# A change to a kernel

A Trainium2 kernel in Tile. Each change is traced through the code before it is run; then its result is given, and at the end why.

## The inputs

From the reference program:

~~~python
D_MODEL = 2048
BATCH = 1
SEQ = 256
DEPTH = 2
GRID_W = 64
CTX_LEN = 256
ROPE_THETA = 10000.0
NORM_EPS = 1e-6
Q_BLOCK = 128
A_HEADS = 4
A_KV_HEADS = 2
A_HEAD_DIM = 128
A_WIDTH = A_HEADS * A_HEAD_DIM
A_KV_WIDTH = A_KV_HEADS * A_HEAD_DIM
LRU_WIDTH = 512
LRU_BLOCKS = 4
LRU_CONV = 4
LRU_C = 8.0
DN_HEADS = 4
DN_HEAD_DIM = 128
DN_WIDTH = DN_HEADS * DN_HEAD_DIM
DN_CONV = 4
DN_CHUNK = 64
MLA_HEADS = 4
MLA_Q_RANK = 384
MLA_KV_RANK = 256
MLA_NOPE = 128
MLA_ROPE = 64
MLA_V = 128
MLA_WIDTH = MLA_HEADS * MLA_V
MIX_WIDTH = A_WIDTH + LRU_WIDTH + DN_WIDTH + MLA_WIDTH
IN_SPLITS = (
    A_WIDTH, A_KV_WIDTH, A_KV_WIDTH, A_WIDTH,
    LRU_WIDTH, LRU_WIDTH,
    3 * DN_WIDTH, DN_WIDTH, 4 * DN_HEADS,
    MLA_Q_RANK, MLA_KV_RANK, MLA_ROPE, MLA_WIDTH,
)
IN_WIDTH = sum(IN_SPLITS)
kernel_name = 'hybrid_parallel_heads_dit_block'
~~~

The reference program's inputs, by name, type and shape:

~~~text
x: float32 [1, 256, 2048]
c: float32 [1, 2048]
ctx: float32 [1, 256, 2048]
c_ctx: float32 [2048]
norm_w: float32 [2, 2048]
w_ada: float32 [2, 2048, 6144]
b_ada: float32 [2, 6144]
w_in: float32 [2, 2048, 5840]
w_out: float32 [2, 2048, 2048]
attn_q_norm: float32 [2, 128]
attn_k_norm: float32 [2, 128]
lru_conv_w: float32 [2, 4, 512]
lru_conv_b: float32 [2, 512]
lru_w_a: float32 [2, 2, 4, 128, 128]
lru_b_a: float32 [2, 2, 512]
lru_w_x: float32 [2, 2, 4, 128, 128]
lru_b_x: float32 [2, 2, 512]
lru_lambda: float32 [2, 2, 512]
dn_conv_w: float32 [2, 4, 1536]
dn_a_log: float32 [2, 2, 4]
dn_dt_bias: float32 [2, 2, 4]
dn_norm_w: float32 [2, 128]
mla_q_norm: float32 [2, 384]
mla_kv_norm: float32 [2, 256]
mla_w_uq: float32 [2, 384, 768]
mla_w_ukv: float32 [2, 256, 1024]
mla_q_qk_norm: float32 [2, 192]
mla_k_qk_norm: float32 [2, 192]
~~~

## The kernel

This version passes the check below. Parts that the changes do not touch are left out, as marked.

~~~python
from contextlib import ExitStack
import numpy as np
import concourse.bass as bass
import concourse.tile as tile
from concourse import mybir
from concourse._compat import with_exitstack
F32 = mybir.dt.float32
F32R = mybir.dt.float32r
BF16 = mybir.dt.bfloat16
AF = mybir.ActivationFunctionType
ALU = mybir.AluOpType
AX = mybir.AxisListType
PSUM = bass.MemoryType.PSUM
LAYERS = 2
DM = 2048
KT = 16
T = 512
TC = 256
EPS = 1e-6
TILES = (
    [f"cq{h}" for h in range(4)] + [f"ck{h}" for h in range(4)] + [f"cv{h}" for h in range(4)]
    + [f"zc{h}" for h in range(4)] + [f"zd{h}" for h in range(4)] + [f"za{h}" for h in range(4)]
# ... lines 23 to 26 left out
TIDX = {n: i for i, n in enumerate(TILES)}
# ... lines 28 to 30 left out
PRM = {}
_n = 0
for _name, _w in (("b_ada", 48), ("norm_w", 16), ("qn_a", 1), ("kn_a", 1), ("lru_cw", 16), ("lru_cb", 4),
                  ("lru_ba", 8), ("lru_bx", 8), ("lru_lam", 8), ("dn_cw", 48), ("dn_nw", 1), ("mq", 3),
                  ("mkv", 2), ("mqn", 1), ("mqr", 1), ("mkn", 1), ("mkr", 1)):
    PRM[_name] = (_n, _n + _w)
    _n += _w
NPRM = _n
CST = {}
_n = 0
for _name, _w in (("ident", 128), ("triF", 128), ("triB", 128), ("sL", 128), ("sU", 128), ("ones", 32),
                  ("permA", 128), ("permD", 128), ("halves", 32)):
    CST[_name] = (_n, _n + _w)
    _n += _w
NCST = _n
def constants():
    f = np.float32
    c = np.zeros((128, NCST), f)
    def put(name, a):
        s, e = CST[name]
        c[: a.shape[0], s:e] = a.reshape(a.shape[0], -1)
# ... lines 52 to 59 left out
    for s in (32, 64):
        same = (i // s) == (j // s)
        ms.append((same & np.where((i // s) % 2 == 0, j <= i, j >= i)).astype(f))
        mo.append(((i // (2 * s) == j // (2 * s)) & ~same).astype(f))
    put("ones", np.ones((128, 32), f))
    def partner(d, half):
        blk = d // (2 * half)
        r = d % (2 * half)
        return blk * 2 * half + (r + half) % (2 * half)
# ... lines 69 to 84 left out
    rows, cols = (t // 64).astype(f), (t % 64).astype(f)
    def tables(dim, reps):
# ... lines 87 to 97 left out
        return np.tile(cs, (reps, 1)), np.tile(sn, (reps, 1))
    rope = np.stack([np.concatenate(tables(128, 1), 1), np.concatenate(tables(64, 2), 1)])
    return c, np.concatenate(ms + mo, 1), s4, rope
class Flow:
    def __init__(self):
        self.clock, self.count = 0.0, 0
        self.tasks, self.done = [], set()
    def spawn(self, gen, delay=0.0):
        self.count += 1
        self.tasks.append([self.clock + delay, self.count, gen, None])
    def mark(self, event):
        self.done.add(event)
    def ready(self):
        for t in self.tasks:
            if t[3] is not None and t[3] in self.done:
                t[0], t[3] = self.clock, None
        return sorted((t for t in self.tasks if t[3] is None), key=lambda t: t[:2])
    def advance(self, t):
        try:
            y = next(t[2])
        except StopIteration:
            self.tasks.remove(t)
            return
        if isinstance(y, str):
            t[3] = y
        else:
            t[0] = self.clock + y
    def run(self, main):
        wait, live = None, True
        while live or self.tasks:
            q = self.ready()
            if q and q[0][0] <= self.clock:
                self.advance(q[0])
                continue
            if wait in self.done:
                wait = None
            if live and wait is None:
                try:
                    wait = next(main)
                except StopIteration:
                    live = False
                continue
            assert q, (wait, [t[3] for t in self.tasks])
            self.clock = q[0][0]
class Block:
    def __init__(self, ctx, tc, io):
        self.tc, self.nc, self.io = tc, tc.nc, io
        self.flow = Flow()
        self.last_pe = self.last_load = self.last_pool = None
        self.sb = ctx.enter_context(tc.tile_pool(name="sb", bufs=1))
        self.ps = ctx.enter_context(tc.tile_pool(name="ps", bufs=1, space=PSUM))
        self.setup()
    BUFS = {
# ... lines 151 to 153 left out
    PBUFS = {"gm": 2, "px": 6}
    def st(self, shape, tag, dtype=F32, name=None):
        return self.sb.tile(shape, dtype, tag=tag, name=name or tag, bufs=self.BUFS.get(tag, 1))
    def pt(self, shape, tag="px"):
        return self.ps.tile(shape, F32, tag=tag, name=tag, bufs=self.PBUFS[tag])
    def one(self, shape, name, dtype=F32):
        return self.sb.tile(shape, dtype, tag=name, name=name, bufs=1)
    def in_order(self, ins, us):
        self.flow.clock += us
        if self.last_pe is not None:
            self.behind(ins.ins, self.last_pe, "TensorE order")
        self.last_pe = ins.ins.name
    def mm(self, out, lhsT, rhs, start=True, stop=True, us=None):
        n = 1
        for s in rhs.shape[1:]:
            n *= s
        passes = 1 if rhs.dtype == F32R else 4
        self.in_order(self.nc.tensor.matmul(out, lhsT=lhsT, rhs=rhs, start=start, stop=stop),
                      us or max(n, 128) * passes / 2400.0)
    def tr(self, out, in_, b=0):
        n = in_.shape[0]
        self.in_order(self.nc.tensor.transpose(out, in_, self.c["ident"][b:b + n, b:b + n]), 0.107)
    def act(self, out, in_, func=AF.Identity, scale=1.0, bias=0.0, **kw):
        if func == AF.Identity and isinstance(bias, float) and bias == 0.0 and isinstance(scale, float):
            func = AF.Copy
        self.nc.scalar.activation(out=out, in_=in_, func=func, scale=scale, bias=bias, **kw)
    def tt(self, out, a, b, op, eng=None):
        i = (eng or self.nc.vector).tensor_tensor(out=out, in0=a, in1=b, op=op)
        if eng is self.nc.gpsimd:
            self.pool(i)
    def stt(self, out, in0, scalar, in1, op0, op1):
        self.nc.vector.scalar_tensor_tensor(out=out, in0=in0, scalar=scalar, in1=in1, op0=op0, op1=op1)
    def ts(self, out, in0, s1, s2, op0, op1=None, eng=None):
        if op1 is None:
            i = (eng or self.nc.vector).tensor_scalar(out=out, in0=in0, scalar1=s1, scalar2=None, op0=op0)
        else:
            i = (eng or self.nc.vector).tensor_scalar(out=out, in0=in0, scalar1=s1, scalar2=s2, op0=op0, op1=op1)
        if eng is self.nc.gpsimd:
            self.pool(i)
    def load(self, out, in_):
        i = self.nc.sync.dma_start(out=out, in_=in_).ins
        if self.last_load is not None:
            self.behind(i, self.last_load, "load order")
        self.last_load = i.name
    def behind(self, i, name, why):
        self.tc.add_manual_dep(i, name, mybir.DependencyInfo(
            mybir.DependencyClass.NoSync, mybir.DependencyReason.DATA), reason=why)
    def pool(self, ins):
        if self.last_pool is not None:
            self.behind(ins.ins, self.last_pool, "Pool order")
        self.last_pool = ins.ins.name
    def hp(self):
        return self.tc.high_priority()
    def rsqrt(self, t, n):
        self.pool(self.nc.gpsimd.tensor_tensor(out=t, in0=t, in1=self.mhalf[:, :n], op=ALU.pow))
    def setup(self):
        nc, io = self.nc, self.io
# ... lines 211 to 220 left out
        self.prm = []
# ... lines 222 to 230 left out
        self.act(th, cc, AF.Tanh, scale=0.5)
        self.stt(th, th, 1.0, cc, ALU.add, ALU.mult)
        sil = self.one([128, 32], "csil")
        self.ts(sil, th, 0.5, None, ALU.mult)
        self.csil = sil.rearrange("p (v k) -> p v k", v=2)
        self.arow = self.one([128, 128], "arow")
        nc.vector.memset(self.arow, 0.0)
        self.mod = [self.one([128, 48, 2], f"mod{l}") for l in range(LAYERS)]
        self.modA = [self.one([128, 16, 2], f"modA{l}") for l in range(LAYERS)]
        self.sp = []
    def softplus(self, x, n, w):
        a, b, z, q = (w[:, i * n:i * n + n] for i in range(4))
        self.act(a, x, AF.Abs)
        self.act(a, a, AF.Exp, scale=-1.0)
        self.ts(b, a, 2.0, None, ALU.add)
        self.nc.vector.reciprocal(out=b, in_=b)
# ... lines 247 to 249 left out
        for k in range(17, 1, -2):
            self.stt(q, q, 1.0 / k, b, ALU.add, ALU.mult)
        self.stt(q, q, 1.0, z, ALU.add, ALU.mult)
        self.ts(a, x, 0.0, None, ALU.max)
        self.stt(q, q, 2.0, a, ALU.mult, ALU.add)
        return q
    def split(self, raw, hi, lo, eng=None):
        self.act(hi, raw)
        self.tt(lo, raw, hi.bitcast(F32), ALU.subtract, eng)
    def unit_list(self):
        io, out = self.io, []
        for l in range(LAYERS):
            for u in range(4):
                out += [io["w_in"][l, TIDX[name], u] for name in self.FIRST]
            for name in self.ORDER:
                out += [io["w_in"][l, TIDX[name], u] for u in range(4)]
            out += [io["w_out"][l, f, u] for f in range(KT) for u in range(4)]
        return iter(out)
    def weights(self):
        while len(self.ahead) < 3:
            src = next(self.units, None)
            if src is None:
                break
            with self.hp():
                raw = self.st([128, 512], "raw")
                self.load(raw, src)
                hi = self.st([128, 512], "hi", F32R)
                lo = self.st([128, 512], "lo", F32R)
                self.nunit += 1
                self.split(raw, hi, lo, self.nc.gpsimd if self.nunit % self.POOL == 0 else None)
            self.ahead.append((hi, lo))
        return self.ahead.pop(0)
    def mac(self, ps, hi, lo, kk, c):
        a, b = self.hs[kk]
        w = slice((kk % 4) * 128, (kk % 4) * 128 + 128)
        self.mm(ps[:, c], hi[:, w], a[:, c], start=(kk == 0), stop=False)
        self.mm(ps[:, c], hi[:, w], b[:, c], start=False, stop=False)
        self.mm(ps[:, c], lo[:, w], a[:, c], start=False, stop=(kk == KT - 1))
    def gemm(self, t0):
        ps = self.pt([128, T], "gm")
        for u in range(4):
            hi, lo = self.weights()
            for kk in range(4 * u, 4 * u + 4):
                self.mac(ps, hi, lo, kk, slice(t0, T))
                yield
        return ps
    def gemm_multi(self, names):
        pss = [self.pt([128, T]) for g in names]
        for u in range(4):
            yield f"h{u}"
            for name, ps in zip(names, pss):
                hi, lo = self.weights()
                for kk in range(4 * u, 4 * u + 4):
                    self.mac(ps, hi, lo, kk, slice(0, T))
                    yield
            self.flow.mark(f"m{u}")
        return pss
    def ada_pe(self, l, ch):
        ps = self.pt([128, 128], "gm")
        for k in range(KT):
            with self.hp():
                raw = self.st([128, 512], "r2" if k % 2 else "c2", name="araw")
                self.load(raw, self.io["w_ada"][l, ch, k])
            for j in range(4):
                self.mm(ps[32 * j:32 * j + 2, :], self.csil[:, :, k], raw[:, 128 * j:128 * j + 128],
                        start=(k == 0), stop=(k == KT - 1), us=0.07)
            yield 0.45
        for j in range(4):
            self.act(self.arow[32 * j:32 * j + 2, :], ps[32 * j:32 * j + 2, :])
        yield 1.5
        pb = self.pt([128, 128], "gm")
        self.tr(pb, self.arow)
        self.ada_fin(l, ch * 4, pb.rearrange("p (j r) -> p j r", j=4)[:, :, 0:2])
    def ada_fin(self, l, c0, pb):
        n, w = pb.shape[1:]
        bias = self.prm[l][0]["b_ada"][:, c0:c0 + n].unsqueeze(2).to_broadcast([128, n, w])
        self.tt(self.mod[l][:, c0:c0 + n, 0:w], pb, bias, ALU.add)
    def mod_a(self, l, j):
        s = slice(4 * j, 4 * j + 4)
        nw = self.prm[l][0]["norm_w"][:, s].unsqueeze(2).to_broadcast([128, 4, 2])
        self.ts(self.modA[l][:, s, :], self.mod[l][:, 16 + 4 * j:20 + 4 * j, :], 1.0, None, ALU.add)
        self.tt(self.modA[l][:, s, :], self.modA[l][:, s, :], nw, ALU.mult)
    def ada_bg(self, items):
        for n, (l, ch, w) in enumerate(items):
            nv = 2 if l == 0 or ch < 8 else 1
            c0 = ch * 4 + 2 * w
            pe = n % 4 in self.on_pe
            acc = [] if pe else [self.st([128, 256], "aacc") for _ in range(nv)]
            for k in range(KT):
                raw = self.st([128, 256], "araw")
                i = self.nc.sync.dma_start(out=raw, in_=self.io["w_ada"][l, ch, k, :, w * 256:w * 256 + 256])
                if k == 0:
                    self.behind(i.ins, self.last_load, "load order")
                acc.append(raw)
                if pe:
                    if k % 2:
                        yield 3.0
                        if k == 1:
                            ps = self.pt([128, 128])
                        for j in range(4):
                            self.mm(ps[32 * j:32 * j + 2, :], self.csil[:, :, k - 1 + j // 2],
                                    acc[k - 1 + j // 2][:, 128 * (j % 2):128 * (j % 2) + 128],
                                    start=(k == 1), stop=(k == KT - 1), us=0.07)
                    continue
                with self.tc.high_priority(-100):
                    for v in range(nv):
                        s = self.csil[:, v, k:k + 1]
                        if k == 0:
                            self.ts(acc[v], raw, s, None, ALU.mult)
                        else:
                            self.stt(acc[v], raw, s, acc[v], ALU.mult, ALU.add)
                if k % 2:
                    yield self.pace
            if pe:
                for j in range(4):
                    self.act(self.arow[32 * j:32 * j + 2, :], ps[32 * j:32 * j + 2, :])
                yield 1.5
                pb = self.pt([128, 128])
                self.tr(pb, self.arow)
                pb = pb.rearrange("p (k i r) -> p k i r", k=2, i=2)
                self.ada_fin(l, c0, pb[:, 0, :, 0:nv])
                m = self.mod[l][:, c0:c0 + 2, 0:nv]
                self.tt(m, pb[:, 1, :, 0:nv], m, ALU.add)
            else:
                yield 4.0
                pb = yield from self.colsum([a[:, 128 * i:128 * i + 128] for a in acc[:nv] for i in range(2)])
                self.ada_fin(l, c0, pb.rearrange("p (v i) r -> p i v r", i=2)[:, 0:2, 0:nv, 0])
            self.flow.mark(f"ada{l}.{ch}.{w}")
    on_pe = ()
    def colsum(self, parts, lhsT=None, j0=0):
        p = self.pt([128, 128])
        for j, x in enumerate(parts, j0):
            k = x.shape[0]
            self.mm(p[32 * j:32 * j + 32, :], (self.c["ones"] if lhsT is None else lhsT)[0:k, :], x, us=0.07)
        return (yield from self.turn(p, j0, len(parts)))
    def turn(self, p, j0, n):
        r = slice(32 * j0, 32 * (j0 + n))
        row = self.st([128, 128], "sr", name="sr")
        self.act(row[r, :], p[r, :])
        yield 1.0
        q = self.pt([128, 128])
        self.tr(q[:, r], row[r, :], 32 * j0)
        return q.rearrange("p (j r) -> p j r", j=4)
    def ssq(self, sq, tiles=range(4), kp=slice(0, 128), lhsT=None):
        return (yield from self.colsum([sq[kp, self.tok(t)] for t in tiles], lhsT, tiles[0]))
    def rows(self, r, n):
        R = self.st([128, 4, 2 * n], "sm", F32R, name="R")
        self.nc.vector.tensor_copy(out=R[:, :, 0:n], in_=r)
        self.tt(R[:, :, n:2 * n], r, R[:, :, 0:n].bitcast(F32), ALU.subtract)
        yield 1.0
        p = self.pt([128, T])
        for t in range(4):
            self.tr(p[0:2 * n, t * 128:t * 128 + 128], R[:, t, :].bitcast(F32))
        RT = self.st([4, T], "sq", F32R, name="RT")
        self.act(RT[0:2 * n, :], p[0:2 * n, :])
        yield 1.5
        return RT
    def bc(self, RT, n, i):
        p = self.pt([128, T])
        self.mm(p, self.sel[0:2 * n, i, :], RT[0:2 * n, :])
        return p
    def sq_add(self, k, x, us=0.7):
        if k == 0:
            self.sqsum = self.pt([128, 128])
        t = self.st([128, T], "t2", name="sqx")
        self.act(t, x, AF.Square)
        yield us
        for j in range(4):
            self.mm(self.sqsum[32 * j:32 * j + 32, :], self.c["ones"], t[:, self.tok(j)], start=(k == 0),
                    stop=(k == KT - 1), us=0.07)
    def rstd(self):
        pb = yield from self.turn(self.sqsum, 0, 4)
        r = self.st([128, 4, 1], "sm", name="rx")
        self.ts(r, pb[:, :, 0:1], 1.0 / DM, EPS, ALU.mult, ALU.add)
        self.rsqrt(r.rearrange("p a b -> p (a b)"), 4)
        yield 2.0
        RT = yield from self.rows(r.to_broadcast([128, 4, 2]), 2)
        p = self.bc(RT, 2, 0)
        self.rbc = self.st([128, T], "oo", name="rbc")
        self.act(self.rbc, p)
    def make_h(self, l, k):
        hi = self.st([128, T], "h", F32R, name="hhi")
        lo = self.st([128, T], "h", F32R, name="hlo")
        u = self.xk[k]
        for half, v in ((0, 1), (1, 0)):
            c = slice(half * TC, half * TC + TC)
            a, b = self.modA[l][:, k, v:v + 1], self.mod[l][:, k, v:v + 1]
            if k % 2:
                self.ts(u[:, c], u[:, c], a, b, ALU.mult, ALU.add)
            else:
                self.act(u[:, c], u[:, c], AF.Identity, scale=a, bias=b)
        self.split(u, hi, lo)
        self.hs.append((hi, lo))
    def start0(self):
        self.xk = []
        for k in range(KT):
            with self.hp():
                x = self.st([128, T], "q2" if k < 12 else "y", name="xk")
                self.load(x, self.io["xT"][k])
            self.xk.append(x)
        self.flow.spawn(self.norm0())
        for u in range(4):
            for ch in (u, 4 + u):
                yield from self.ada_pe(0, ch)
            self.flow.spawn(self.quarter0(u))
    def norm0(self):
        for k in range(KT):
            yield from self.sq_add(k, self.xk[k])
        yield from self.rstd()
        for k in range(KT):
            self.tt(self.xk[k], self.xk[k], self.rbc, ALU.mult, self.nc.gpsimd if k % 2 else None)
        self.flow.mark("x")
    def quarter0(self, u):
        self.mod_a(0, u)
        yield "x"
        for k in range(4 * u, 4 * u + 4):
            self.make_h(0, k)
        yield 10.0
        self.flow.mark(f"h{u}")
    def start1(self):
        yield 2.0
        yield from self.rstd()
        self.xk = []
        for u in range(4):
            for k in range(4 * u, 4 * u + 4):
                x = self.st([128, T], "y", name="xk")
                self.nc.sync.dma_start(out=x, in_=self.xsrc[k])
                self.xk.append(x)
                self.tt(x, x, self.rbc, ALU.mult)
                self.make_h(1, k)
            self.flow.mark(f"h{u}")
    def conv(self, ps, w, bias, t0, tag="t2"):
        n = (T - t0) // TC
        acc = self.st([128, T], tag, name="cacc")
        self.act(acc[:, t0:], ps[:, t0:], AF.Identity, scale=w[2], bias=bias)
        a = acc[:, t0:].rearrange("p (b t) -> p b t", b=n)
        p = ps[:, t0:].rearrange("p (b t) -> p b t", b=n)
        for j, d, s in ((0, slice(2, 256), slice(0, 254)), (1, slice(1, 256), slice(0, 255)),
                        (3, slice(0, 255), slice(1, 256))):
            self.stt(a[:, :, d], p[:, :, s], w[j], a[:, :, d], ALU.mult, ALU.add)
        return acc
    def gate(self, ps):
        t0 = self.t0
        th = self.st([128, T], "t2", name="zt")
        self.act(th[:, t0:], ps[:, t0:], AF.Tanh, scale=0.5)
        return th
    def z_tile(self, g, h, ps):
        t0 = self.t0
        y = self.st([128, T], "y", name=f"y{g}{h}")
        th = self.gate(ps)
        self.stt(y[:, t0:], th[:, t0:], 1.0, ps[:, t0:], ALU.add, ALU.mult)
        self.y[g, h] = y
        self.flow.mark(f"z{g}{h}")
        return
        yield
    def zb_tile(self, n, ps):
        t0 = self.t0
        th = self.gate(ps)
        self.stt(th[:, t0:], th[:, t0:], 1.0, ps[:, t0:], ALU.add, ALU.mult)
        y = self.y["b", n]
        self.stt(y[:, t0:], th[:, t0:], 0.5, y[:, t0:], ALU.mult, ALU.mult)
        return
        yield
    def y_mul(self, g, h, o, c):
        y = self.y[g, h]
        self.stt(y[:, c], o, 0.5, y[:, c], ALU.mult, ALU.mult)
    def y_spill(self, g, h):
        i = 4 * "cda".index(g) + h
        self.nc.sync.dma_start(out=self.yd[i][:, self.t0:], in_=self.y[g, h][:, self.t0:])
    def c_gates(self, u):
        nc = self.nc
        pb = self.pt([128, 4, 128])
# ... lines 522 to 524 left out
        row = self.prm[self.l][1]
        def sm(name):
            return self.one([128, 4, 2, 4], "g_" + name)
        w = self.st([128, TC], "ct", name="gw")
# ... lines 529 to 555 left out
        G, EG, ED, EL, NB = sm("G"), sm("EG"), sm("ED"), sm("EL"), sm("NB")
# ... lines 557 to 564 left out
        DB = self.one([128, 4, 4], "g_DB")
# ... lines 566 to 569 left out
        self.act(u, ps, AF.Identity, scale=self.prm[self.l][0]["mkr"])
        sq = self.st([128, T], "sq", name="sq")
# ... lines 572 to 586 left out
        pb = yield from self.ssq(sq, kp=slice(0, 64))
# ... lines 588 to 595 left out
        acc = self.conv(ps, [cw[:, 4 * i + j:4 * i + j + 1] for j in range(4)], 0.0, t0)
# ... lines 597 to 601 left out
        sq = self.st([128, T], "sq", name="csq")
# ... lines 603 to 605 left out
    def c_keys(self, pss):
# ... lines 607 to 614 left out
        for p in range(2):
            r = rk[:, 2 * p:2 * p + 2, :]
            yield 2.5
            RT = yield from self.rows(r.rearrange("p h t -> p t h"), 2)
# ... lines 619 to 628 left out
    def cq_tile(self, h, ps):
        tl = slice(self.qt[0], 4)
        q = self.cq[h] = self.st([128, T], "q2", name=f"cq{h}")
        pb = yield from self.c_tile("q", h, ps, q)
        self.ts(self.vq[:, tl, h:h + 1], pb[:, tl, 0:1], 128 * EPS, 512 * EPS * EPS, ALU.mult, ALU.add)
        self.flow.mark(f"cq{h}")
    def cv_tile(self, h, ps):
        v = self.cv[h] = self.st([128, T], "q2", name=f"cv{h}")
        yield from self.c_tile("v", h, ps, v)
        if h == 3:
            yield 4.0
        self.flow.mark(f"cv{h}")
    def tok(self, t):
        return slice(t * 128, t * 128 + 128)
    def b4(self, m):
        return m.unsqueeze(1).to_broadcast([128, 4, 128])
    def c_lower(self):
        nc, gg = self.nc, self.gg
        C = self.st([128, 2, 4, 4, 32], "p4", name="C")
        self.E, self.LLT = [], []
        for t in range(4):
            tok = self.tok(t)
            GT = self.st([128, 2, 4, 128], "p4", name="GT")
# ... lines 652 to 654 left out
            B = self.st([128, 4, 128], "e", name="B")
# ... lines 656 to 663 left out
            E = self.st([128, 4, 128], "c2", name="E")
# ... lines 665 to 674 left out
            LLT = self.st([128, 4, 128], "r2", name="LLT")
# ... lines 676 to 687 left out
    def c_sub(self):
        nc = self.nc
        L = self.st([128, 32, 32], "p4", name="Ls")
        X = self.st([128, 32, 32], "p4", name="Xs")
        self.pool(nc.gpsimd.dma_start(out=L, in_=self.ls.rearrange("s (b r) c -> (s b) r c", b=4)))
        eng = nc.gpsimd
# ... lines 694 to 711 left out
    def c_at(self, t):
        pq = self.pt([128, 4, 128])
        pe = self.pt([128, 4, 128])
        tok = self.tok(t)
        for h in range(4):
            self.mm(pq[:, h, :], self.ck[h][:, tok], self.cq[h][:, tok])
        for h in range(4):
            self.tr(pe[:, h, :], self.E[t][:, h, :])
        A = self.E[t]
        self.act(A, pe)
        self.tt(A, A, pq, ALU.mult)
    def c_level(self, t):
        nc = self.nc
        b4 = self.b4
        FG = self.st([128, 8, 128], "p4", name="FG")
# ... lines 727 to 732 left out
        FF = self.st([128, 8, 128], "p4", name="FF")
# ... lines 734 to 738 left out
        F, FT = FF[:, 0:4, :], FF[:, 4:8, :]
        LLT = self.LLT[t]
        for lev in range(2):
# ... lines 742 to 744 left out
            Z, YT = FG[:, 0:4, :], FG[:, 4:8, :]
# ... lines 746 to 748 left out
            P = self.st([128, 4, 128], "r2", name="P")
# ... lines 750 to 761 left out
            else:
                for h in range(4):
                    self.mm(py[:, h, :], P[:, h, :], YT[:, h, :])
                X = self.st([128, 4, 128], "c2", name="XT")
                self.tt(X, FT, py, ALU.add)
        self.XT.append(X)
    def c_bk(self, t):
        gg = self.gg
        tok = self.tok(t)
        out = [self.st([128, 8, 128], "p4", name="bk") for _ in range(2)]
        for c, g, s in ((self.cv, "bh", slice(0, 4)), (self.ck, "ED", slice(4, 8))):
            p = self.pt([128, 4, 128])
            for h in range(4):
                self.tr(p[:, h, :], c[h][:, tok])
            for d in range(2):
                self.tt(out[d][:, s, :], p, gg[g][:, t, d, :].unsqueeze(2).to_broadcast([128, 4, 128]), ALU.mult)
        self.bk[t] = out
# ... lines 779 to 797 left out
    def c_lane(self, d):
        s = None
        for si, t in enumerate(((0, 1, 2, 3), (1, 0, 3, 2))[d]):
            if si == 2:
                self.flow.mark(f"half{d}")
                yield "lat"
            s = yield from self.c_step(d, t, si, s)
# ... lines 805 to 808 left out
        tok = self.tok(t)
# ... lines 810 to 867 left out
        sq = self.st([128, 128], "rt", name="osq")
# ... lines 869 to 879 left out
        self.act(o, po, AF.Identity, scale=self.prm[self.l][0]["dn_nw"])
# ... lines 881 to 888 left out
        n, S = len(chains), {}
# ... lines 890 to 903 left out
    def a_score(self, c):
        nk, rs = c["nk"], c["rs"]()
        S = self.pt([128, T])
# ... lines 907 to 912 left out
        P = self.st([128, T], "e", name="P")
        self.act(P[:, :nk], S[:, :nk], AF.Exp, scale=rs, bias=m[:, 1:2], accum_out=m[:, 2:3])
        self.nc.vector.reciprocal(out=m[:, 3:4], in_=m[:, 2:3])
        self.ts(P[:, :nk], P[:, :nk], m[:, 3:4], None, ALU.mult)
        return P
    def a_turn(self, c, P):
        nt = c["nk"] // 128
        pt = self.pt([128, 4, 128])
        for i in range(nt):
            self.tr(pt[:, i, :], P[:, i * 128:i * 128 + 128])
        PT = self.st([128, 4, 128], "r2", name="PT")
        self.act(PT[:, :nt, :], pt[:, :nt, :])
        return PT
    def a_out(self, c, PT):
        nt = c["nk"] // 128
        po = self.pt([128, 128])
        for i in range(nt):
            self.mm(po, c["v"](i), PT[:, i, :], start=(i == 0), stop=(i == nt - 1))
        g, h, t = c["to"]
        self.y_mul(g, h, po, self.tok(t))
        if t == 3:
            self.y_spill(g, h)
            self.flow.mark(f"{g}{h}")
    def rope_tab(self, i):
        t = self.st([128, 2, TC], "oo", name="rope")
        self.nc.sync.dma_start(out=t, in_=self.io["rope"][i].rearrange("p (a t) -> p a t", a=2))
        return t
    def rope(self, x, perm, tab):
        lat = x[:, TC:T]
        pp = self.pt([128, TC])
        self.mm(pp, self.c[perm], lat)
        t = self.st([128, TC], "rt")
        self.tt(t, pp, tab[:, 1, :], ALU.mult)
        self.tt(lat, lat, tab[:, 0, :], ALU.mult)
        self.tt(lat, lat, t, ALU.add)
    def ak_tile(self, g, ps):
        prm = self.prm[self.l][0]
# ... lines 950 to 957 left out
        self.act(k, ps, AF.Identity, scale=prm["kn_a"])
        sq = self.st([128, T], "sq", name="sq")
# ... lines 960 to 962 left out
        pb = yield from self.ssq(sq)
        self.ts(rk[:, :, g:g + 1], pb[:, :, 0:1], 1.0 / 128, EPS, ALU.mult, ALU.add)
        self.rope(k, "permA", self.atab)
        if g == 1:
            self.rsqrt(rk.rearrange("p t g -> p (t g)"), 8)
            yield 3.5
            RT = yield from self.rows(rk, 2)
# ... lines 970 to 974 left out
    def av_tile(self, g, ps):
        u = self.st([128, T], "sq", name="vu")
        self.act(u, ps)
        yield 1.5
        pt = self.pt([128, 4, 128])
        for t in range(4):
            self.tr(pt[:, t, :], u[:, t * 128:t * 128 + 128])
        self.act(self.aV[:, :, g, :], pt)
        self.flow.mark(f"av{g}")
# ... lines 984 to 988 left out
        sq = self.st([128, T], "sq", name="sq")
        self.act(sq[:, t0:], ps[:, t0:], AF.Square)
        yield 2.0
        pb = yield from self.ssq(sq, qt)
# ... lines 993 to 997 left out
    def a_chains(self):
        out = []
        for h in range(4):
            g = h // 2
            for t in self.qt:
                out.append(dict(
                    nk=TC if t < 2 else T, rs=lambda h=h, t=t: self.ars[:, h, t:t + 1],
                    qk=lambda h=h, g=g, t=t: [(self.aQ[h][:, self.tok(t)], self.aK[g])],
                    v=lambda i, g=g: self.aV[:, i, g, :], to=("a", h, t),
                    after=("ak", "av1", f"aq{h}", f"za{h}")))
        return out
    def dkv_tile(self, i, ps):
# ... lines 1010 to 1018 left out
        sq = self.st([128, T], "t2", name="sq")
# ... lines 1020 to 1023 left out
        pb = yield from self.ssq(self.dsk)
# ... lines 1025 to 1027 left out
        RT = yield from self.rows(sk.to_broadcast([128, 4, 2]), 2)
# ... lines 1029 to 1042 left out
        sq = self.st([128, T], "t2", name="sq")
# ... lines 1044 to 1049 left out
        pb = yield from self.ssq(self.dsq, self.qt)
        self.ts(self.dvq[:, tl], pb[:, tl, 0:1], 192 * EPS / 384, 192 * EPS * EPS, ALU.mult, ALU.add)
        self.flow.mark("dq")
    def d_group(self):
        yield "scan"
        yield "dkv"
        yield "dq"
        self.dtab = self.rope_tab(1)
        self.dp = {}
        for p in range(2):
            yield from self.d_pair(p)
            self.flow.mark(f"dp{p}")
    def d_weights(self, p):
        nc, l = self.nc, self.l
        prm = self.prm[l][0]
# ... lines 1065 to 1076 left out
    def d_pair(self, p):
        prm = self.prm[self.l][0]
# ... lines 1079 to 1082 left out
        KN = [self.st([128, T], "q2", name="KN") for _ in range(2)]
        KR = self.st([128, T], "c2", name="KR")
        V = self.st([128, 4, 2, 128], "p4", name="dV")
# ... lines 1086 to 1112 left out
        QN = [self.st([128, T], "q2", name="QN") for _ in range(2)]
        QR = self.st([128, T], "c2", name="QR")
# ... lines 1115 to 1137 left out
        RT = yield from self.rows(rk, 2)
# ... lines 1139 to 1145 left out
    def d_chains(self):
        out = []
        for h in range(4):
            p, hh = divmod(h, 2)
            r = slice(64 * hh, 64 * hh + 64)
            for t in self.qt:
                def qk(p=p, hh=hh, r=r, t=t):
                    KN, KR, QN, QR = self.dp[p][0:4]
                    return [(QN[hh][:, self.tok(t)], KN[hh]), (QR[r, self.tok(t)], KR[r, :])]
# ... lines 1155 to 1160 left out
        prm = self.prm[self.l][0]
# ... lines 1162 to 1173 left out
    def bx_tile(self, n, ps):
        nc, t0 = self.nc, self.t0
        prm = self.prm[self.l][0]
# ... lines 1177 to 1182 left out
        xs = self.conv(ps, [cw[:, 4 * n + j:4 * n + j + 1] for j in range(4)], prm["lru_cb"][:, n:n + 1], 0, "r2")
# ... lines 1184 to 1222 left out
        self.tt(y[:, t0:], hs[0][:, t0:], hs[1][:, t0:], ALU.add)
        self.y["b", n] = y
        self.flow.mark(f"b{n}")
    POOL = 1000
    FIRST = ["krab"] + [f"ck{h}" for h in range(4)] + ["ak0"]
    ORDER = (["ak1", "av0", "av1", "aq0", "za0", "aq1", "za1", "aq2", "za2", "aq3", "za3"]
             + [f"cq{h}" for h in range(4)] + [f"cv{h}" for h in range(4)] + [f"zc{h}" for h in range(4)]
             + ["dkv0", "dkv1", "dq0", "dq1", "dq2", "zd0", "zd1", "bx0", "bx1", "zd2", "zd3", "bx2", "bx3"]
             + [f"zb{h}" for h in range(4)])
    AFTER = {"cq2": "a1", "cv0": "a3", "zc0": "a1", "zc2": "a3", "dkv0": "half0", "dq0": "lat", "zd2": "scan",
             "bx0": "scan", "bx2": "d1", "zb0": "b3"}
    def layer(self, l):
        nc, flow = self.nc, self.flow
        self.l = l
        self.qt = [0, 1, 2, 3] if l < LAYERS - 1 else [2, 3]
        self.t0 = 0 if l < LAYERS - 1 else TC
        self.yd = self.tc.dram_tile([12, 128, T], F32, name=f"yd{l}")
        self.hs, self.y, self.cq, self.cv = [], {}, {}, {}
        self.vq = self.one([128, 4, 4], "vq")
        flow.done = {e for e in flow.done if e.startswith("ada")}
        flow.spawn(self.start0() if l == 0 else self.start1())
        pss = yield from self.gemm_multi(self.FIRST)
        if l == 0:
            self.pace = 2.8
            flow.spawn(self.ada_bg([(0, ch, w) for ch in range(8, 12) for w in range(2)]
                                   + [(1, 4 * a + j, w) for j in range(4) for a in range(2) for w in range(2)]))
        else:
            self.pace = 4.0
            flow.spawn(self.ada_bg([(1, ch, w) for ch in range(8, 12) for w in range(2)]))
        flow.spawn(self.krab(pss[0]))
        flow.spawn(self.ak_tile(0, pss[5]))
        flow.spawn(self.c_keys(pss[1:5]))
        flow.spawn(self.c_scan())
        flow.spawn(self.d_group())
        flow.spawn(self.attend(self.a_chains()))
        flow.spawn(self.attend(self.d_chains()))
        todo = {"ak": self.ak_tile, "av": self.av_tile, "aq": self.aq_tile, "cq": self.cq_tile, "cv": self.cv_tile,
                "dkv": self.dkv_tile, "dq": self.dq_tile, "bx": self.bx_tile, "zb": self.zb_tile}
        for name in self.ORDER:
            if name in self.AFTER and (l == 0 or name != "dkv0"):
                yield self.AFTER[name]
            g, i = name[:-1], int(name[-1])
            ps = yield from self.gemm(self.t0 if g in ("cq", "dq", "aq") or g[0] == "z" else 0)
            flow.spawn(todo[g](i, ps) if g in todo else self.z_tile(g[1], i, ps))
        yield "d3"
        self.pace = 2.0
        yield from self.out_proj(l)
    def out_proj(self, l):
        nc, t0, flow = self.nc, self.t0, self.flow
# ... lines 1272 to 1284 left out
        for f in range(KT):
# ... lines 1286 to 1296 left out
            else:
                nc.sync.dma_start(out=self.io["out"][f], in_=xo[:, TC:])
        if l == 0:
            self.xsrc = x1d
            for j in range(4):
                for a in range(2):
                    yield f"ada1.{4 * a + j}.1"
                self.mod_a(1, j)
    def stream(self):
        self.xsrc = self.io["xT"]
        self.units, self.ahead, self.nunit = self.unit_list(), [], 0
        for l in range(LAYERS):
            yield from self.layer(l)
    def run(self):
        self.flow.run(self.stream())
@with_exitstack
def block_kernel(ctx: ExitStack, tc: tile.TileContext, io):
    Block(ctx, tc, io).run()
def layout(i):
    L = LAYERS
    a = {}
    a["xT"] = np.concatenate([i["ctx"][0], i["x"][0]], 0).T.reshape(KT, 128, T)
    a["cc"] = np.concatenate([i["c"][0].reshape(KT, 128).T, i["c_ctx"].reshape(KT, 128).T], 1)
    a["w_ada"] = i["w_ada"].reshape(L, KT, 128, 12, 512).transpose(0, 3, 1, 2, 4)
    w = i["w_in"]
    cols = []
    for n in TILES:
# ... lines 1324 to 1343 left out
    def fm(x):
        return x.reshape(L, -1, 128).transpose(0, 2, 1)
    def taps(x):
        return x.reshape(L, 4, -1, 128).transpose(0, 3, 2, 1).reshape(L, 128, -1)
    one = np.ones((L, 16, 1), np.float32)
# ... lines 1349 to 1363 left out
def kernel(**inputs):
# ... lines 1365 to 1368 left out
    io = {}
    for name, a in arrays.items():
        io[name] = nc.dram_tensor(name, a.shape, mybir.dt.from_np(a.dtype), kind="ExternalInput").ap()
    io["out"] = nc.dram_tensor("out", (KT, 128, TC), F32, kind="ExternalOutput").ap()
# ... lines 1373 to 1378 left out
~~~

## The check

Each version is built for the chip and then run in the instruction-level simulator with its race detector on. The run must end, and the outputs must be finite and agree with the reference within bounds. A version can fail by a data race, a semaphore race, a deadlock, NaN or inf, wrong values, a read of memory that it has not written, or a refusal by the build. The simulator fills memory that was never written with NaN and refuses most reads of bytes that still belong to an earlier tile. Tile gives a tile its slot at its first write; tiles of one tag take their slots in the order in which the code first writes them, while other ready work may be reordered; a deadlock over slots is found when the kernel is built. The race detector takes semaphore waits and drains, with what follows from them, as order. Queue order serves between TensorE's matmuls and transposes, except in the row-tile case below; on another engine it does not order a compute instruction's write after an earlier compute instruction's read, whatever the distance. It also counts as data races, when nothing orders them, two engines on one PSUM bank and 32-partition quadrant, reads included; two matmuls from different row tiles of one tiling mode into one bank and quadrant; and two Pool instructions in which different Q7 cores both read or both write the same 16 partitions, the cores being counted from each operand's start partition. A wait on an engine's compute instruction covers its earlier compute instructions. Most reads of SBUF or PSUM bytes last written under another tensor's name are refused, padding included.

## Change 1, to the kernel above

~~~diff
--- before.py
+++ after.py
@@ -38,7 +38,7 @@
 NPRM = _n
 CST = {}
 _n = 0
-for _name, _w in (("ident", 128), ("triF", 128), ("triB", 128), ("sL", 128), ("sU", 128), ("ones", 32),
+for _name, _w in (("ident", 128), ("triF", 128), ("triB", 128), ("sL", 128), ("sU", 128), ("ones", 128),
                   ("permA", 128), ("permD", 128), ("halves", 32)):
     CST[_name] = (_n, _n + _w)
     _n += _w
@@ -61,7 +61,7 @@
         same = (i // s) == (j // s)
         ms.append((same & np.where((i // s) % 2 == 0, j <= i, j >= i)).astype(f))
         mo.append(((i // (2 * s) == j // (2 * s)) & ~same).astype(f))
-    put("ones", np.ones((128, 32), f))
+    put("ones", np.ones((128, 128), f))
     def partner(d, half):
         blk = d // (2 * half)
         r = d % (2 * half)
@@ -233,8 +233,6 @@
         sil = self.one([128, 32], "csil")
         self.ts(sil, th, 0.5, None, ALU.mult)
         self.csil = sil.rearrange("p (v k) -> p v k", v=2)
-        self.arow = self.one([128, 128], "arow")
-        nc.vector.memset(self.arow, 0.0)
         self.mod = [self.one([128, 48, 2], f"mod{l}") for l in range(LAYERS)]
         self.modA = [self.one([128, 16, 2], f"modA{l}") for l in range(LAYERS)]
         self.sp = []
@@ -253,14 +251,15 @@
         self.ts(a, x, 0.0, None, ALU.max)
         self.stt(q, q, 2.0, a, ALU.mult, ALU.add)
         return q
-    def split(self, raw, hi, lo, eng=None):
+    def split(self, raw, hi, lo):
         self.act(hi, raw)
-        self.tt(lo, raw, hi.bitcast(F32), ALU.subtract, eng)
+        self.tt(lo, raw, hi.bitcast(F32), ALU.subtract)
     def unit_list(self):
         io, out = self.io, []
         for l in range(LAYERS):
-            for u in range(4):
-                out += [io["w_in"][l, TIDX[name], u] for name in self.FIRST]
+            for g in range(0, KT, self.GROUP[l]):
+                c = slice(g % 4 * 128, (g % 4 + self.GROUP[l]) * 128)
+                out += [io["w_in"][l, TIDX[name], g // 4, :, c] for name in self.FIRST]
             for name in self.ORDER:
                 out += [io["w_in"][l, TIDX[name], u] for u in range(4)]
             out += [io["w_out"][l, f, u] for f in range(KT) for u in range(4)]
@@ -271,17 +270,18 @@
             if src is None:
                 break
             with self.hp():
-                raw = self.st([128, 512], "raw")
+                n = src.shape[1]
+                raw = self.st([128, 512], "raw")[:, 0:n]
                 self.load(raw, src)
-                hi = self.st([128, 512], "hi", F32R)
-                lo = self.st([128, 512], "lo", F32R)
-                self.nunit += 1
-                self.split(raw, hi, lo, self.nc.gpsimd if self.nunit % self.POOL == 0 else None)
+                hi = self.st([128, 512], "hi", F32R)[:, 0:n]
+                lo = self.st([128, 512], "lo", F32R)[:, 0:n]
+                self.split(raw, hi, lo)
             self.ahead.append((hi, lo))
         return self.ahead.pop(0)
     def mac(self, ps, hi, lo, kk, c):
         a, b = self.hs[kk]
-        w = slice((kk % 4) * 128, (kk % 4) * 128 + 128)
+        j = kk % (hi.shape[1] // 128)
+        w = slice(j * 128, j * 128 + 128)
         self.mm(ps[:, c], hi[:, w], a[:, c], start=(kk == 0), stop=False)
         self.mm(ps[:, c], hi[:, w], b[:, c], start=False, stop=False)
         self.mm(ps[:, c], lo[:, w], a[:, c], start=False, stop=(kk == KT - 1))
@@ -295,14 +295,14 @@
         return ps
     def gemm_multi(self, names):
         pss = [self.pt([128, T]) for g in names]
-        for u in range(4):
-            yield f"h{u}"
-            for name, ps in zip(names, pss):
+        n = self.GROUP[self.l]
+        for g in range(0, KT, n):
+            yield f"h{g + n - 1}"
+            for ps in pss:
                 hi, lo = self.weights()
-                for kk in range(4 * u, 4 * u + 4):
+                for kk in range(g, g + n):
                     self.mac(ps, hi, lo, kk, slice(0, T))
                     yield
-            self.flow.mark(f"m{u}")
         return pss
     def ada_pe(self, l, ch):
         ps = self.pt([128, 128], "gm")
@@ -319,38 +319,28 @@
         yield 1.5
         pb = self.pt([128, 128], "gm")
         self.tr(pb, self.arow)
-        self.ada_fin(l, ch * 4, pb.rearrange("p (j r) -> p j r", j=4)[:, :, 0:2])
-    def ada_fin(self, l, c0, pb):
-        n, w = pb.shape[1:]
-        bias = self.prm[l][0]["b_ada"][:, c0:c0 + n].unsqueeze(2).to_broadcast([128, n, w])
-        self.tt(self.mod[l][:, c0:c0 + n, 0:w], pb, bias, ALU.add)
-    def mod_a(self, l, j):
-        s = slice(4 * j, 4 * j + 4)
-        nw = self.prm[l][0]["norm_w"][:, s].unsqueeze(2).to_broadcast([128, 4, 2])
-        self.ts(self.modA[l][:, s, :], self.mod[l][:, 16 + 4 * j:20 + 4 * j, :], 1.0, None, ALU.add)
+        pb = pb.rearrange("p (j r) -> p j r", j=4)
+        for w in range(2):
+            self.ada_fin(l, ch, w, pb[:, 2 * w:2 * w + 2, 0:2])
+    def ada_fin(self, l, ch, w, pb):
+        c0 = 16 * w + 2 * ch if ch < 8 else 4 * ch + 2 * w
+        v = pb.shape[2]
+        bias = self.prm[l][0]["b_ada"][:, c0:c0 + 2].unsqueeze(2).to_broadcast([128, 2, v])
+        self.tt(self.mod[l][:, c0:c0 + 2, 0:v], pb, bias, ALU.add)
+    def mod_a(self, l, e):
+        s = slice(2 * e, 2 * e + 2)
+        nw = self.prm[l][0]["norm_w"][:, s].unsqueeze(2).to_broadcast([128, 2, 2])
+        self.ts(self.modA[l][:, s, :], self.mod[l][:, 16 + 2 * e:18 + 2 * e, :], 1.0, None, ALU.add)
         self.tt(self.modA[l][:, s, :], self.modA[l][:, s, :], nw, ALU.mult)
     def ada_bg(self, items):
-        for n, (l, ch, w) in enumerate(items):
+        for l, ch, w in items:
             nv = 2 if l == 0 or ch < 8 else 1
-            c0 = ch * 4 + 2 * w
-            pe = n % 4 in self.on_pe
-            acc = [] if pe else [self.st([128, 256], "aacc") for _ in range(nv)]
+            acc = [self.st([128, 256], "aacc") for _ in range(nv)]
             for k in range(KT):
                 raw = self.st([128, 256], "araw")
                 i = self.nc.sync.dma_start(out=raw, in_=self.io["w_ada"][l, ch, k, :, w * 256:w * 256 + 256])
                 if k == 0:
                     self.behind(i.ins, self.last_load, "load order")
-                acc.append(raw)
-                if pe:
-                    if k % 2:
-                        yield 3.0
-                        if k == 1:
-                            ps = self.pt([128, 128])
-                        for j in range(4):
-                            self.mm(ps[32 * j:32 * j + 2, :], self.csil[:, :, k - 1 + j // 2],
-                                    acc[k - 1 + j // 2][:, 128 * (j % 2):128 * (j % 2) + 128],
-                                    start=(k == 1), stop=(k == KT - 1), us=0.07)
-                    continue
                 with self.tc.high_priority(-100):
                     for v in range(nv):
                         s = self.csil[:, v, k:k + 1]
@@ -360,27 +350,16 @@
                             self.stt(acc[v], raw, s, acc[v], ALU.mult, ALU.add)
                 if k % 2:
                     yield self.pace
-            if pe:
-                for j in range(4):
-                    self.act(self.arow[32 * j:32 * j + 2, :], ps[32 * j:32 * j + 2, :])
-                yield 1.5
-                pb = self.pt([128, 128])
-                self.tr(pb, self.arow)
-                pb = pb.rearrange("p (k i r) -> p k i r", k=2, i=2)
-                self.ada_fin(l, c0, pb[:, 0, :, 0:nv])
-                m = self.mod[l][:, c0:c0 + 2, 0:nv]
-                self.tt(m, pb[:, 1, :, 0:nv], m, ALU.add)
-            else:
-                yield 4.0
-                pb = yield from self.colsum([a[:, 128 * i:128 * i + 128] for a in acc[:nv] for i in range(2)])
-                self.ada_fin(l, c0, pb.rearrange("p (v i) r -> p i v r", i=2)[:, 0:2, 0:nv, 0])
+            yield self.rest
+            pb = yield from self.colsum([a[:, 128 * i:128 * i + 128] for a in acc for i in range(2)])
+            self.ada_fin(l, ch, w, pb.rearrange("p (v i) r -> p i v r", i=2)[:, 0:2, 0:nv, 0])
             self.flow.mark(f"ada{l}.{ch}.{w}")
-    on_pe = ()
+    rest = 9.0
     def colsum(self, parts, lhsT=None, j0=0):
         p = self.pt([128, 128])
         for j, x in enumerate(parts, j0):
             k = x.shape[0]
-            self.mm(p[32 * j:32 * j + 32, :], (self.c["ones"] if lhsT is None else lhsT)[0:k, :], x, us=0.07)
+            self.mm(p[32 * j:32 * j + 32, :], (self.c["ones"] if lhsT is None else lhsT)[0:k, 0:32], x, us=0.07)
         return (yield from self.turn(p, j0, len(parts)))
     def turn(self, p, j0, n):
         r = slice(32 * j0, 32 * (j0 + n))
@@ -415,30 +394,31 @@
         self.act(t, x, AF.Square)
         yield us
         for j in range(4):
-            self.mm(self.sqsum[32 * j:32 * j + 32, :], self.c["ones"], t[:, self.tok(j)], start=(k == 0),
+            self.mm(self.sqsum[32 * j:32 * j + 32, :], self.c["ones"][:, 0:32], t[:, self.tok(j)], start=(k == 0),
                     stop=(k == KT - 1), us=0.07)
     def rstd(self):
-        pb = yield from self.turn(self.sqsum, 0, 4)
-        r = self.st([128, 4, 1], "sm", name="rx")
-        self.ts(r, pb[:, :, 0:1], 1.0 / DM, EPS, ALU.mult, ALU.add)
-        self.rsqrt(r.rearrange("p a b -> p (a b)"), 4)
+        v = self.st([128, 128], "sr", name="var")
+        self.ts(v, self.sqsum, 1.0 / DM, EPS, ALU.mult, ALU.add)
+        r = self.st([128, 128], "sr", name="rms")
+        self.act(r, v, AF.Sqrt)
+        self.nc.vector.reciprocal(out=r, in_=r)
+        self.ts(r, r, 1.0 / 32, None, ALU.mult)
         yield 2.0
-        RT = yield from self.rows(r.to_broadcast([128, 4, 2]), 2)
-        p = self.bc(RT, 2, 0)
+        p = self.pt([128, T])
+        for j in range(4):
+            b = slice(32 * j, 32 * j + 32)
+            self.mm(p[:, self.tok(j)], self.c["ones"][b, :], r[b, :])
         self.rbc = self.st([128, T], "oo", name="rbc")
         self.act(self.rbc, p)
-    def make_h(self, l, k):
+    def make_h(self, l, k, x):
         hi = self.st([128, T], "h", F32R, name="hhi")
         lo = self.st([128, T], "h", F32R, name="hlo")
-        u = self.xk[k]
         for half, v in ((0, 1), (1, 0)):
             c = slice(half * TC, half * TC + TC)
             a, b = self.modA[l][:, k, v:v + 1], self.mod[l][:, k, v:v + 1]
-            if k % 2:
-                self.ts(u[:, c], u[:, c], a, b, ALU.mult, ALU.add)
-            else:
-                self.act(u[:, c], u[:, c], AF.Identity, scale=a, bias=b)
-        self.split(u, hi, lo)
+            self.stt(x[:, c], x[:, c], a, self.rbc[:, c], ALU.mult, ALU.mult)
+            self.act(hi[:, c], x[:, c], AF.Identity, bias=b)
+            self.stt(lo[:, c], x[:, c], b, hi[:, c].bitcast(F32), ALU.add, ALU.subtract)
         self.hs.append((hi, lo))
     def start0(self):
         self.xk = []
@@ -448,36 +428,42 @@
                 self.load(x, self.io["xT"][k])
             self.xk.append(x)
         self.flow.spawn(self.norm0())
-        for u in range(4):
-            for ch in (u, 4 + u):
-                yield from self.ada_pe(0, ch)
-            self.flow.spawn(self.quarter0(u))
+        self.arow = self.st([128, 128], "ct", name="arow")
+        self.nc.vector.memset(self.arow, 0.0)
+        yield 13.0
+        for e in range(8):
+            yield from self.ada_pe(0, e)
+            self.flow.spawn(self.eighth0(e))
     def norm0(self):
         for k in range(KT):
             yield from self.sq_add(k, self.xk[k])
         yield from self.rstd()
-        for k in range(KT):
-            self.tt(self.xk[k], self.xk[k], self.rbc, ALU.mult, self.nc.gpsimd if k % 2 else None)
         self.flow.mark("x")
-    def quarter0(self, u):
-        self.mod_a(0, u)
+    def eighth0(self, e):
+        self.mod_a(0, e)
         yield "x"
-        for k in range(4 * u, 4 * u + 4):
-            self.make_h(0, k)
-        yield 10.0
-        self.flow.mark(f"h{u}")
+        for k in range(2 * e, 2 * e + 2):
+            self.make_h(0, k, self.xk[k])
+        yield 4.0
+        self.flow.mark(f"h{2 * e + 1}")
     def start1(self):
+        xs = []
+        def load(k):
+            xs.append(self.st([128, T], "y", name="xk"))
+            self.nc.sync.dma_start(out=xs[k], in_=self.xsrc[k])
+        for k in range(6):
+            load(k)
         yield 2.0
         yield from self.rstd()
-        self.xk = []
-        for u in range(4):
-            for k in range(4 * u, 4 * u + 4):
-                x = self.st([128, T], "y", name="xk")
-                self.nc.sync.dma_start(out=x, in_=self.xsrc[k])
-                self.xk.append(x)
-                self.tt(x, x, self.rbc, ALU.mult)
-                self.make_h(1, k)
-            self.flow.mark(f"h{u}")
+        for e in range(8):
+            for w in range(2):
+                yield f"ada1.{e}.{w}"
+            self.mod_a(1, e)
+            for k in range(2 * e, 2 * e + 2):
+                if k >= 6:
+                    load(k)
+                self.make_h(1, k, xs[k])
+            self.flow.mark(f"h{2 * e + 1}")
     def conv(self, ps, w, bias, t0, tag="t2"):
         n = (T - t0) // TC
         acc = self.st([128, T], tag, name="cacc")
@@ -1223,7 +1209,7 @@
         self.tt(y[:, t0:], hs[0][:, t0:], hs[1][:, t0:], ALU.add)
         self.y["b", n] = y
         self.flow.mark(f"b{n}")
-    POOL = 1000
+    GROUP = (2, 4)
     FIRST = ["krab"] + [f"ck{h}" for h in range(4)] + ["ak0"]
     ORDER = (["ak1", "av0", "av1", "aq0", "za0", "aq1", "za1", "aq2", "za2", "aq3", "za3"]
              + [f"cq{h}" for h in range(4)] + [f"cv{h}" for h in range(4)] + [f"zc{h}" for h in range(4)]
@@ -1243,9 +1229,9 @@
         flow.spawn(self.start0() if l == 0 else self.start1())
         pss = yield from self.gemm_multi(self.FIRST)
         if l == 0:
-            self.pace = 2.8
+            self.pace = 2.3
             flow.spawn(self.ada_bg([(0, ch, w) for ch in range(8, 12) for w in range(2)]
-                                   + [(1, 4 * a + j, w) for j in range(4) for a in range(2) for w in range(2)]))
+                                   + [(1, e, w) for e in range(8) for w in range(2)]))
         else:
             self.pace = 4.0
             flow.spawn(self.ada_bg([(1, ch, w) for ch in range(8, 12) for w in range(2)]))
@@ -1298,13 +1284,9 @@
                 nc.sync.dma_start(out=self.io["out"][f], in_=xo[:, TC:])
         if l == 0:
             self.xsrc = x1d
-            for j in range(4):
-                for a in range(2):
-                    yield f"ada1.{4 * a + j}.1"
-                self.mod_a(1, j)
     def stream(self):
         self.xsrc = self.io["xT"]
-        self.units, self.ahead, self.nunit = self.unit_list(), [], 0
+        self.units, self.ahead = self.unit_list(), []
         for l in range(LAYERS):
             yield from self.layer(l)
     def run(self):
@@ -1317,7 +1299,10 @@
     a = {}
     a["xT"] = np.concatenate([i["ctx"][0], i["x"][0]], 0).T.reshape(KT, 128, T)
     a["cc"] = np.concatenate([i["c"][0].reshape(KT, 128).T, i["c_ctx"].reshape(KT, 128).T], 1)
-    a["w_ada"] = i["w_ada"].reshape(L, KT, 128, 12, 512).transpose(0, 3, 1, 2, 4)
+    wa = i["w_ada"].reshape(L, KT, 128, 3 * DM)
+    a["w_ada"] = np.concatenate([wa[..., :2 * DM].reshape(L, KT, 128, 2, 8, 256).transpose(0, 4, 1, 2, 3, 5)
+                                .reshape(L, 8, KT, 128, 512),
+                                wa[..., 2 * DM:].reshape(L, KT, 128, 4, 512).transpose(0, 3, 1, 2, 4)], 1)
     w = i["w_in"]
     cols = []
     for n in TILES:
~~~

### Trace

1. The hunks, in order.
- `CST`, `put`: "ones" grows from 32 to 128 columns; later offsets move by 96.
- `setup`: `arow` and its memset leave.
- `split`: loses `eng`.
- `unit_list`, `weights`, `mac`, `gemm_multi`: FIRST units hold `GROUP[l]` k-tiles; tags raw, hi, lo sliced to `n` columns; events `h{g+n-1}`; marks `m{u}` go.
- `ada_pe`, `ada_fin`, `mod_a`: new column map `c0`, pairs in place of fours.
- `ada_bg`: dead PE path removed; `rest` 9.0.
- `colsum`, `sq_add`: `ones[:, 0:32]`.
- `rstd`: two "sr" tiles, Sqrt, reciprocal, four matmuls with K=32 into one "px" tile `[128, T]`.
- `make_h`: folds `rbc` in, writes `hi`, `lo` per half.
- `start0`, `eighth0`, `start1`: `arow` under tag "ct", eight groups, six early "y" loads.
- `layer`, `out_proj`, `stream`, `layout`: item order, `mod_a(1, ·)` moved, `w_ada` reordered.

2. Ones. `put` writes `c[:128, s:e]` with 128 columns, equal to the new `CST` width. `colsum` slices `[0:k, 0:32]`, which also fits the 32-wide "halves"; `sq_add` slices likewise. The loading of `self.c` lies in left-out lines of setup.

3. Weight units. Layer 0, `GROUP` 2: g=0 gives unit 0, columns 0:256; g=2 unit 0, 256:512; g=6 unit 1, 256:512; g=14 unit 3, 256:512. In `mac`, `j = kk % 2`: kk=2 gives j=0, original column 256, which is k-tile 2 of unit 0; kk=15 gives j=1, column 384 of unit 3. Layer 1: g=4 gives columns 0:512 of unit 1, `j = kk % 4`. Both lists run g outside, name inside. Load, split and matmul all use `[:, 0:n]`, so no unwritten column is read.

4. Events. Layer 0 waits on h1, h3, …, h15, and `eighth0` marks `h{2e+1}` for e=0..7. Layer 1 waits on h3, h7, h11, h15, marked in `start1`. `self.hs` must fill in k order: tasks released by "x" sort on `t[:2]`, clock then spawn count, so e rises. `start1` waits on `ada1.{e}.{w}`, kept by `flow.done = {e ... if e.startswith("ada")}` and marked for all sixteen items. No printed line waits on `m{u}`.

5. Column map. `wa[..., :4096]` is reshaped to (2, 8, 256) and transposed so that chunk e holds shift columns e·256.. in its first half and scale columns 2048+e·256.. in its second. In tiles of 128: w=0 is tile 2e+i, w=1 is 16+2e+i. `c0 = 16*w + 2*ch`: ch=0 gives 0 and 16, ch=3 gives 6 and 22, ch=7 gives 14 and 30. For ch=8, w=0: 32; ch=11, w=1: 46, covering 46:48. `mod_a(e)` reads 16+2e:18+2e, written by `ada_fin(l, e, 1)` beforehand. With nv=1, `colsum` gets two parts, `turn` writes columns 0:64, and the view `[:, 0:2, 0:1, 0]` reads columns 0 and 32. The indices agree.

6. `arow`. It is now a "ct" tile, cleared by `memset(self.arow, 0.0)` in `start0` before the first `ada_pe`, and last read by the transpose for e=7. The remaining users are all in `ada_pe`, layer 0 only. `c_gates` takes "ct" in tasks spawned after `gemm_multi`, which needs h15, hence after that last read was issued. All 128 partitions are written under this name before any read.

7. `make_h` arithmetic. `x·a·rbc`, then `hi = round(x + b)`, `lo = (x + b) − hi`: the same value as before with the products reordered. Each `stt` has two SBUF inputs starting at partition 0 and a `[128, 1]` scalar at partition 0. Both halves are written, covering 0:512. `rbc` exists first: "x" is marked after `rstd`, and `start1` calls `rstd` before the loop.

8. Slots. `v` and `r` are both "sr"; `self.act(r, v, AF.Sqrt)` writes r while reading v, needing two slots. `start1` holds six "y" tiles at once. `BUFS` is in left-out lines, so neither count can be tested. For "px": six `pss` tiles plus `sqsum` and `p` share six slots, but slots are taken at first write; `sqsum` is released after the `ts` into v and `p` after the copy into `rbc`, both before any h event lets `mac` write `pss`. No cycle arises from the printed lines.

9. `rstd` values. `sq_add` leaves in `sqsum[32j:32j+32, :]` 32 equal rows: the sum of squares of token tile j. All 128 partitions are written, so `ts(v, self.sqsum, …)` reads defined data. r is rstd/32; the matmul sums 32 equal rows into 128 partitions, giving rstd. The Trainium skill, ScalarE: Activation LUTs, gives sqrt a loose error budget; a bound violation is possible but not shown.

10. `rstd` matmul placement. `p = self.pt([128, T])` is 512 fp32 per partition, 2048 bytes, exactly one bank. The loop:
- j=0: operands at partitions 0:32, output bytes 0–511, all 128 partitions.
- j=1: partitions 32:64, bytes 512–1023.
- j=2: partitions 64:96, bytes 1024–1535.
- j=3: partitions 96:128, bytes 1536–2047.

Each is a single group; `start=True` clears bits, not data, so earlier columns survive. The Trainium skill, TensorE: Matmul & The Clock Gate, states that the row tile comes from the operands' start partition, with 0/32/64/96 legal, and that K=32 matmuls in distinct row groups run concurrently. So the four are row tiles 0, 32, 64, 96 of one mode (K=32, M=128), each writing all four quadrants of the same bank.

11. Does anything order them? `mm` calls `in_order`, which calls `behind` with `DependencyClass.NoSync`: issue order only, no semaphore. The column ranges are disjoint, and two TensorE instructions on one bank get queue order from Tile, nothing more. No other engine's instruction sits between j and j+1; all four depend only on r and "ones". The Trainium skill, PSUM — Partial Sum Buffer, says different row tiles must not reach one bank at the same time, that software has to separate them, and that such writes collide on the chip. The check counts exactly this as a data race. The neighbours differ in kind: `colsum` and `sq_add` vary the output partition with operands from one start partition, which are column tiles on separate quadrants; the removed `bc` was one matmul from partition 0. The pair j=0, j=1 is therefore unordered on one bank and quadrant.

12. Removed waits. The Pool multiplies in `norm0` and the Pool `rsqrt` go; their consumers now depend on `rbc` through tile accesses. The `yield f"ada1..."` lines of `out_proj` reappear in `start1`. Space: "ones" adds 384 bytes per partition while the dedicated `arow` gives back 512.

13. Weighing. The row-tile conflict in `rstd` holds on every schedule and is met early, in `norm0` of layer 0, before any projection. A slot deadlock on "sr" or "y" would come earlier, at build, but depends on counts that are not printed, and the Sqrt error would show only at the end. The version is expected to build and then stop on a data race between the matmuls `self.mm(p[:, self.tok(j)], self.c["ones"][b, :], r[b, :])` in one PSUM bank.

Verdict before the run: it fails with a data race (chance of passing: 6 in 100).

### Result

The version failed with a data race.

~~~text
PsumBankConflict: PSUM bank conflict (core 0): PE WRITE(px_272) and the earlier PE WRITE(px_272) both use PSUM bank 5, partitions 0-31, and nothing orders them: the earlier instruction is PE instruction #89 and engine PE is only synchronized with PE instructions through #76. PSUM collision: two Tensor Engine matmuls from different row tiles (stationary operands at SBUF partitions 0 and 32, tiling mode 32x128) write the same PSUM bank quadrant (partitions 0-127 and 0-127) without ordering. The PE array runs different row tiles of one tiling mode concurrently; on trn2 this is NRT error 1004 (PSUM_COLLISION) at 4 or more fp32 columns per matmul and silently wrong sums at 1-2 columns.
Prior Instruction I-273 :  PE Matmult wait:S[DVE_49]>=8 out=[dt.float32@px_272_set:[[512, 128], [1, 128]]] in=[dt.float32@rms_250_set:[[128, 32], [1, 128]], dt.float32@cst_61_set+640:[[1056, 32], [1, 128]]] start_tensor_calc=True stop_tensor_calc=True tile_size=(32, 128) tile_position=(0, 0) 
Current Instruction I-274 :  PE Matmult out=[dt.float32@px_272_set+128:[[512, 128], [1, 128]]] in=[dt.float32@rms_250_set+4096:[[128, 32], [1, 128]], dt.float32@cst_61_set+34432:[[1056, 32], [1, 128]]] start_tensor_calc=True stop_tensor_calc=True tile_size=(32, 128) tile_position=(32, 0) 
~~~

## Trying a fix

Steps 10 and 11 found it: I-273 and I-274 are the j=0 and j=1 matmuls of `rstd`, tile positions (0, 0) and (32, 0), both in bank 5 through `px_272`. A repair needs one full-height row tile; masking `r` supplies it without further PSUM slots.

~~~diff
--- before.py
+++ after.py
@@ -403,10 +403,10 @@
         self.act(r, v, AF.Sqrt)
         self.nc.vector.reciprocal(out=r, in_=r)
-        self.ts(r, r, 1.0 / 32, None, ALU.mult)
+        d = self.st([128, T], "t2", name="rdiag")
+        for j in range(4):
+            self.ts(d[:, self.tok(j)], r, self.c["ident"][:, 32 * j:32 * j + 1], None, ALU.mult)
         yield 2.0
         p = self.pt([128, T])
-        for j in range(4):
-            b = slice(32 * j, 32 * j + 32)
-            self.mm(p[:, self.tok(j)], self.c["ones"][b, :], r[b, :])
+        self.mm(p, self.c["ones"], d)
         self.rbc = self.st([128, T], "oo", name="rbc")
         self.act(self.rbc, p)
~~~

Column 32j of `ident` keeps only row 32j of `r`, so one matmul with K=128 sums a single nonzero term per column and returns rstd without the factor 1/32. No second row tile remains. The new `rdiag` takes a "t2" slot after the `sqx` tiles are used; no bytes are added. The build already passed the "sr" and "y" counts. What remains is a fault hidden behind the first, or the Sqrt error. Chance of passing: 85 in 100.

The patched version passed the check.

The pass confirms that one full-height matmul in `rstd` ends the bank conflict, and that masking with `ident` columns gives values within the bounds; the patched version was not run on a chip. Four masking operations and one matmul replace the scaling by 1/32 and the four matmuls; the masking was not tested alone. A repair did not need a full-height row tile, as the try says: semaphore waits between the four matmuls, or a bank for each, would also separate them. The patch also leaned on left-out lines for the contents of `ident` and the number of "t2" slots; the pass settles both for the check.

## Why change 1 failed

The deciding rule, from the message and the Trainium skill, PSUM — Partial Sum Buffer: different row tiles of one tiling mode may not write one bank and quadrant without synchronisation; disjoint columns do not help. The kernel before the change was protected because its `bc` filled the bank with one matmul from partition 0.

A chip would meet the fault too (not run): that page reports error 1004 at four or more fp32 columns per matmul, and these have 128.

The trace in hindsight. Step 11 decided it, on the placement from step 10.

Step 8 rested on the left-out `BUFS`; the version built and ran, so neither two "sr" tiles nor six "y" tiles deadlocked. Step 9's doubt on Sqrt accuracy is settled for the check only: the patched version keeps `AF.Sqrt`, and was not run on a chip. Steps 2 and 6 leaned partly on left-out lines, those that load `self.c` and those that call `c_gates`; the patched version keeps those edits and passes.

To carry over. When a change slices matmul operands at start partitions in different row tiles (for example K=32 blocks at 0, 32, 64, 96), check whether the outputs share a PSUM bank and quadrant. Disjoint columns and TensorE issue order do not separate row tiles; a semaphore wait or a bank each does, and matmuls that stay on one row tile do not meet the rule.
